# A change to a kernel

A Trainium2 kernel in raw Bass. Each change is traced through the code before it is run; then its result is given, and at the end why.

## The inputs

From the reference program:

~~~python
D_MODEL = 1024
BATCH = 1
SEQ = 512
DEPTH = 2
HEAD_DIM = 64
N_HEADS = D_MODEL // HEAD_DIM
SB_HEADS = N_HEADS // 2
NSA_HEADS = N_HEADS - SB_HEADS
NSA_KV_GROUPS = 2
FOX_HEADS = N_HEADS
CMP_LEN = 32
CMP_STRIDE = 16
SEL_LEN = 64
SEL_TOP = 16
WINDOW = 512
N_BRANCH = 3
Q_BLOCK = 128
ROPE_THETA = 500000.0
ROT_DIM = HEAD_DIM // 4
D_FF = 256 * ((8 * D_MODEL // 3 + 255) // 256)
CONV_WIDTH = 3
NORM_EPS = 1e-6
N_EVEN = (DEPTH + 1) // 2
N_ODD = DEPTH // 2
SB_W = SB_HEADS * HEAD_DIM
NSA_QW = NSA_HEADS * HEAD_DIM
NSA_KVW = NSA_KV_GROUPS * HEAD_DIM
EVEN_SPLITS = (SB_W, SB_W, SB_W, NSA_QW) + (NSA_KVW,) * 6 + (NSA_HEADS * N_BRANCH,)
EVEN_IN = sum(EVEN_SPLITS)
FOX_W = FOX_HEADS * HEAD_DIM
ODD_SPLITS = (FOX_W, FOX_W, FOX_W, FOX_HEADS)
ODD_IN = sum(ODD_SPLITS)
DEPTH_2 = 1
CTX_LEN = 256
GRID_W = 64
NA_HEADS = 8
NA_WIDTH = NA_HEADS * HEAD_DIM
NA_WIN_ROWS = 8
NA_WIN_COLS = 16
GM_GROUPS = 8
GM_CHUNK = 128
GM_WIDTH = D_MODEL // 2
PEER_HEADS = 8
EPS = 1e-6
def setup_inputs(seed=0):
    out = dict(first_inputs(seed))
    for name, value in second_inputs(seed + 1).items():
        if name != "x":
            out[name + "_2"] = value
    return out
def setup_inputs(seed=0):
    import zlib
    import numpy as np
    out = dict(_drawn_inputs(seed))
    spreads = {}
    factors = {'attn_norm': 2.957,
     'ev_cmp_pos_k': 8.0,
     'ffn_conv_b': 3.838,
     'final_norm': 2.691,
     'ctx_2': 6.579,
     'c_ctx_2': 4.355,
     'ada_b_2': 3.747,
     'norm1_g_2': 8.0,
     'norm2_g_2': 192.842,
     'na_rpb_2': 200.0,
     'gm_ln_g_2': 64.0,
     'gm_bs_2': 34.594,
     'w_proj_a_2': 2.861,
     'final_g_2': 178.181}
    for name, (base, spread) in spreads.items():
        noise = np.random.default_rng([zlib.crc32(name.encode()), seed]).standard_normal(out[name].shape)
        drawn = base * np.exp(spread * noise) if base else spread * noise
        out[name] = jnp.asarray(drawn.astype(out[name].dtype))
    for name, factor in factors.items():
        out[name] = (out[name] * factor).astype(out[name].dtype)
    return out
~~~

## The kernel

This version passes the check below. Parts that the changes do not touch are left out, as marked.

~~~python
import itertools
from contextlib import ExitStack
import numpy as np
import concourse.bass as bass
from concourse import mybir
F32 = mybir.dt.float32
F32R = mybir.dt.float32r
U32 = mybir.dt.uint32
ALU = mybir.AluOpType
ACT = mybir.ActivationFunctionType
AX = mybir.AxisListType
P = 128
D = 1024
KT = D // P
# ... lines 15 to 27 left out
N_ADA = 6 * KT
# ... lines 29 to 32 left out
TD = T - P
# ... lines 34 to 42 left out
for _name, _n in (("attn_norm", 16), ("ffn_norm", 16), ("final_norm", 8), ("norm1", 8), ("norm2", 8),
                  ("final_g", 8), ("conv_w", 2 * 3 * FFT), ("conv_b", 2 * FFT), ("b_f", 1), ("ada_b", N_ADA),
# ... lines 45 to 50 left out
for _name, _n in (("cos", T), ("sin", T), ("cos_cmp", 32), ("sin_cmp", 32), ("perm", P), ("ident", P),
# ... lines 52 to 62 left out
    def next(self, *event):
        self.n += self.step
        if event:
            self.marks[event] = self.n
        return self.sem, self.step
    def mark(self, *event):
        self.marks[event] = self.n
    def here(self):
        return self.sem, self.n
    def at(self, *event):
        return self.sem, self.known[event] if self.known else 1
# ... lines 74 to 78 left out
    def at(self, u):
        name, n = self.known.get(u, ("act_done", 1))
        return self.signals[name].sem, n
def program(nc, io, table):
    top = ExitStack()
    te, ve, sc, gp, sy = nc.tensor, nc.vector, nc.scalar, nc.gpsimd, nc.sync
# ... lines 85 to 92 left out
    def sb(stack, name, shape, dt=F32):
        return stack.enter_context(nc.sbuf_tensor(name, shape, dt))
    bank = [top.enter_context(nc.psum_tensor(f"bank{b}", [P, 512], F32)) for b in range(8)]
    lin = bank[0:2]
# ... lines 97 to 106 left out
    ident = sb(top, "ident", [P, P])
    ones = sb(top, "ones", [P, P])
    mod = sb(top, "mod", [P, N_ADA, 2])
    scaled_g = sb(top, "scaled_g", [P, 3, KT])
    sums = sb(top, "sums", [P, 2 * T])
    acc, nv = sums[:, 0:T], sums[:, T:2 * T]
# ... lines 113 to 115 left out
    def col(name, k=0, n=1):
        return cols[:, COLS[name] + k:COLS[name] + k + n]
    def tabs(name, n):
        return io["tabs"][:, TABS[name]:TABS[name] + n]
# ... lines 120 to 135 left out
    def fetch_weights(U):
        for u in U:
# ... lines 138 to 140 left out
            sy.dma_start(w_raw[s][:, 0:width(u)], io[src][fetched[src]]).then_inc(*w_in[s].next(u))
# ... lines 142 to 151 left out
    def split_hi(u):
        if u < n_units:
# ... lines 154 to 157 left out
            sc.activation(w_hi[s][:, 0:n], w_raw[raw_slot[u]][:, 0:n], ACT.Copy).then_inc(*w_hi_made.next(u))
    def split_lo(u):
        if u < n_units:
            s, n = u % 2, width(u)
            ve.wait_ge(*w_hi_made.at(u))
            ve.tensor_tensor(w_lo[s][:, 0:n], w_raw[raw_slot[u]][:, 0:n], w_hi[s][:, 0:n], ALU.subtract).then_inc(*w_lo_made.next(u))
    def split_lo_pool(u):
        if u < n_units:
            s, n = u % 2, width(u)
            gp.wait_ge(*w_hi_made.at(u))
            gp.tensor_tensor(w_lo[s][:, 0:n], w_raw[raw_slot[u]][:, 0:n], w_hi[s][:, 0:n], ALU.subtract).then_inc(*w_lo_made.next(u))
    def unit(u, groups, ready=None):
# ... lines 170 to 174 left out
        for low in (False, True):
            if low:
                te.wait_ge(*w_lo_made.at(u))
            for out, blocks in groups:
                for k, (w, hi, lo) in enumerate(blocks):
# ... lines 180 to 182 left out
                    for wt, moving in (((wl, hi),) if low else ((wh, hi), (wh, lo))):
                        m = te.matmul(out, wt, moving, start=(not low and k == 0 and moving is hi), stop=(low and k == len(blocks) - 1))
# ... lines 185 to 204 left out
    def loaded(name):
        return signal(name, 16)
    cols_in, ident_in = loaded("cols_in"), loaded("ident_in")
    x_in = [loaded(f"x_in{j}") for j in range(4)]
    def inputs(name, gain):
        sc.dma_start(cols[:, :], io["cols"]).then_inc(*cols_in.next("in"))
        for j in range(4):
            sc.dma_start(x[:, 2 * j:2 * j + 2, :], io["x"][:, 2 * j:2 * j + 2, :]).then_inc(*x_in[j].next("in"))
        sc.dma_start(ident[:, :], tabs("ident", P)).then_inc(*ident_in.next("in"))
# ... lines 214 to 224 left out
        ve.wait_ge(*ident_in.at("in"))
        add_squares_pool(name)
        ended("inputs")
    def parts_scalar(name, k, gain):
        sc.activation(h_hi[:, k, :], x[:, k, :], ACT.Identity, scale=gain(k)).then_inc(*act.next("h hi", name, k))
    def parts_vector(name, k, gain):
        ve.wait_ge(*act.at("h hi", name, k))
        ve.scalar_tensor_tensor(h_lo[:, k, :], x[:, k, :], gain(k), h_hi[:, k, :], ALU.mult, ALU.subtract).then_inc(*dve.next("h", name, k))
# ... lines 233 to 236 left out
    def add_squares_pool(name):
        gp.memset(acc[:, :], 0.0).then_inc(*pool.next())
        for k in range(KT):
            gp.wait_ge(*act.at("square", name, k))
            gp.wait_ge(*pool.here())
            gp.tensor_tensor(acc[:, :], acc[:, :], hf[k % 2][:, :], ALU.add).then_inc(*pool.next("squares", name, k))
# ... lines 243 to 256 left out
    def rstd_scalar(name):
# ... lines 258 to 260 left out
        sc.activation(ny[:, :], t_bank[1][:, :], ACT.Copy).then_inc(*act.next(name, "rstd"))
    def inverse_root(name, v, t, y):
# ... lines 263 to 269 left out
        ve.scalar_tensor_tensor(y, t, 1.5, y, ALU.add, ALU.mult).then_inc(*dve.next(name, "y"))
        ve.wait_ge(*dve.here())
    def diagonal(diag, y, n=TT):
        return ve.tensor_tensor(diag[:, 0:n * P].rearrange("p (j q) -> p j q", q=P), ident[:, :].unsqueeze(1).to_broadcast([P, n, P]),
                                y.unsqueeze(2).to_broadcast([P, n, P]), ALU.mult)
    def rstd_vector(name):
        ve.wait_ge(*pe.at(name, "sum"))
        ve.tensor_scalar(stat[:, 0:4], t_bank[0][:, 0:4], 1.0 / D, EPS, ALU.mult, ALU.add).then_inc(*dve.next())
# ... lines 278 to 290 left out
    def shifted_scalar(name, k, hi, n, shift):
        sc.wait_ge(*dve.at(name, "scaled", k))
        sc.activation(hi[:, k, :], hf[k % 2][:, 0:n], ACT.Identity, bias=shift(k)).then_inc(*act.next(name, "hi", k))
    def shifted_vector(name, src, rows, hi, lo, n, gain, shift):
        for k in range(KT + 1):
# ... lines 296 to 299 left out
            if k:
                ve.wait_ge(*act.at(name, "hi", k - 1))
                ve.scalar_tensor_tensor(lo[:, k - 1, :], hf[(k - 1) % 2][:, 0:n], shift(k - 1), hi[:, k - 1, :], ALU.add, ALU.subtract).then_inc(*dve.next("h", name, k - 1))
# ... lines 303 to 322 left out
    def norm_out(name, before, squares, gain, store):
# ... lines 324 to 327 left out
        def scalar():
# ... lines 329 to 331 left out
            for k in range(1, KT, 2):
                sc.wait_ge(*dve.at(name, "x", k))
                sc.dma_start(io["out"][:, k - 1:k + 1, :], x[:, k - 1:k + 1, :]).then_inc(*store.next("out", k))
# ... lines 335 to 345 left out
    def twin_norm(name, ctx_name, before, squares, cx, hc_hi, hc_lo):
# ... lines 347 to 374 left out
        def scalar():
# ... lines 376 to 380 left out
            sc.activation(ny[:, :], s_bank[1][:, :], ACT.Copy).then_inc(*act.next("final", "rstd"))
# ... lines 382 to 386 left out
        def vector():
            after(ve, before)
            ve.tensor_tensor(both_g, col("final_norm", 0, KT), scaled_g[:, 0, :], ALU.mult).then_inc(*dve.next())
            ve.wait_ge(*pe.at(name, "sum"))
            ve.tensor_scalar(v[:, 0:6], t_bank[0][:, 0:6], 1.0 / D, EPS, ALU.mult, ALU.add).then_inc(*dve.next())
# ... lines 392 to 396 left out
            ve.tensor_scalar(v[:, 6:10], v[:, 6:10], EPS, None, ALU.add).then_inc(*dve.next())
# ... lines 398 to 408 left out
        def gpsimd():
            gp.wait_ge(*act.at("final", "rstd"))
            for k in range(KT):
                gp.wait_ge(*dve.at(name, "scaled", k))
                gp.tensor_scalar(x[:, k, :], x[:, k, :], col("final_norm", k), None, ALU.mult).then_inc(*pool.next())
# ... lines 414 to 428 left out
    def out_vector(name, U, then=None, gain=None, by=None):
        for n, u in enumerate(U):
            split_lo(u + 1)
            ve.wait_ge(*w_used.at(u))
            if by is None:
                ve.tensor_tensor(x[:, n, :], lin[u % 2][:, :], x[:, n, :], ALU.add).then_inc(*dve.next(name, "x", n))
            else:
                ve.scalar_tensor_tensor(x[:, n, :], lin[u % 2][:, :], by(n), x[:, n, :], ALU.mult, ALU.add).then_inc(*dve.next(name, "x", n))
# ... lines 437 to 439 left out
    def out_proj(name, before, hi, lo, then, gain=None, by=None):
        U = take(KT)
        blocks = [(k, hi[:, k, :], lo[:, k, :]) for k in range(KT)]
# ... lines 443 to 458 left out
    def turn(vT, s, tiles):
        for j in range(tiles):
            m = te.transpose(s[:, j * P:(j + 1) * P], vT[:, j * P:(j + 1) * P], ident[:, :])
        return m
    def turned(v_nat, s, tiles):
        return sc.activation(v_nat, s[:, 0:tiles * P].rearrange("p (j d) -> p j d", j=tiles), ACT.Copy)
# ... lines 465 to 480 left out
    def nsa(norm_name, st, o_hi, o_lo):
        names = ("gates", "k_cmp", "v_cmp", "k_sel", "k_win", "v_sel", "v_win")
        U, UQ = dict(zip(names, take(7))), take(4)
# ... lines 484 to 492 left out
        vals = [sb(st, f"v_branch{b}", [P, TT, P]) for b in range(2)]
        raw = sb(st, "nsa_raw", [P, T])
        ta = sb(st, "rope_a", [P, T])
        tb = sb(st, "rope_b", [P, T])
        q = [sb(st, f"nsa_q{s}", [P, T]) for s in range(2)]
# ... lines 498 to 504 stand in the diff
        cw = [sb(first, f"cmp_w{n}", [P, CMP_LEN, DH]) for n in range(2)]
        made = {n: sb(first, f"made_{n}", [24 if n == "gates" else P, T]) for n in names}
        blk = [sb(first, f"cmp_blocks{n}", [P, CMP_LEN, 32]) for n in range(2)]
        k_rows = sb(first, "k_cmp_rows", [32, P])
# ... lines 509 to 516 stand in the diff
        def rope_vector(name, dst, src, n, c, s, scratch):
            ve.wait_ge(*dve.here())
            ve.tensor_tensor(ta[:, 0:n], src, c, ALU.mult).then_inc(*dve.next())
            ve.wait_ge(*pe.at("rope", name))
            ve.tensor_tensor(tb[:, 0:n], scratch, s, ALU.mult).then_inc(*dve.next("rope", name))
            ve.wait_ge(*dve.here())
            ve.tensor_tensor(dst, ta[:, 0:n], tb[:, 0:n], ALU.add).then_inc(*dve.next("roped", name))
        def first_tensor():
# ... lines 525 to 538 left out
            te.wait_ge(*ident_in.at("in"))
            for j in range(TT):
                m = te.transpose(x_bank[:, j * 32:j * 32 + 24], made["gates"][:, j * P:(j + 1) * P], ident[0:24, 0:24])
# ... lines 542 to 547 left out
            te.transpose(x_bank[:, 0:N_CMP], k_rows[0:N_CMP, :], ident[0:N_CMP, 0:N_CMP]).then_inc(*pe.next("turned", "k rows"))
# ... lines 549 to 561 left out
            run(h_unit(UQ[0]))
# ... lines 563 to 565 left out
        def first_scalar():
            sc.dma_start(tab[:, :], io["tabs"][:, TABS["cos"]:TABS["cos"] + 2 * T + 64 + P]).then_inc(*tab_in.next("in"))
            sc.dma_start(neg[:, :], tabs("causal_neg", P)).then_inc(*neg_in.next("in"))
            sc.dma_start(cneg[:, :, :], tabs("cmp_neg", TT * 32).rearrange("p (t c) -> p t c", t=TT)).then_inc(*cneg_in.next("in"))
            for n in range(2):
                sc.dma_start(cw[n][:, :, :], io["cmp_w"][n]).then_inc(*cw_in[n].next("in"))
# ... lines 572 to 577 left out
            sc.activation(silu[:, :, :], col("c", 0, 16).rearrange("p (k c) -> p k c", c=2), ACT.Sigmoid).then_inc(*act.next("sigmoid c"))
# ... lines 579 to 581 left out
            split_hi(UQ[0] + 1)
# ... lines 583 to 586 left out
        def first_vector():
# ... lines 588 to 593 left out
            def blocks(n, name):
                ve.wait_ge(*dve.at("made", name))
                for half in range(2):
                    pe_cols = col("pe_v" if n else "pe_k", 16 * half, 16)
                    ve.tensor_tensor(blk[n][:, 16 * half:16 * half + 16, 0:N_CMP],
                                     made[name][:, 16 * half:16 * half + 496].rearrange("p (c s) -> p s c", s=16),
                                     pe_cols.unsqueeze(2).to_broadcast([P, 16, N_CMP]), ALU.add).then_inc(*dve.next())
# ... lines 601 to 605 left out
            take_made("gates")
            split_lo(U["k_sel"])
            take_made("k_cmp")
            blocks(0, "k_cmp")
            ve.wait_ge(*pe.at("turned", "gates"))
# ... lines 611 to 617 stand in the diff
            for hh in range(2):
                ve.tensor_copy(k_rows[0:N_CMP, head_rows(hh)], o_banks[hh][0:N_CMP, 256:256 + DH]).then_inc(*dve.next("k rows"))
            split_lo(U["v_sel"])
            take_made("k_sel")
            ve.wait_ge(*pe.at("turned", "k rows"))
# ... lines 623 to 632 left out
            split_lo(UQ[0])
            take_made("v_sel")
            rope_vector("k_win", keys[1][:, :], made["k_win"][:, :], T, cos, sin, t_bank[1][:, :])
            split_lo(UQ[1])
            take_made("v_win")
            ve.wait_ge(*w_used.at(UQ[0]))
            scaled(raw[:, :], lin[UQ[0] % 2][:, :]).then_inc(*dve.next("raw", 0))
            bank_of.taken(UQ[0], dve)
            ve.wait_ge(*dve.here())
# ... lines 642 to 667 stand in the diff
            ve.tensor_tensor(mod[:, 12 * p:12 * p + 12, :], lin[UQ[p] % 2][:, 256:280].rearrange("p (n c) -> p n c", c=2), bias,
                             ALU.add).then_inc(*dve.next("mod", p))
            bank_of.taken(UQ[p], dve)
        slots = 4 * TT * 3
        def place(g):
            m, b = divmod(g, 3)
            p, i = divmod(m, TT)
            return m, b, p, i, (N_CMP if b == 0 else (i + 1) * P)
        def tensor():
            query = None
            for g in range(slots + 3):
# ... lines 679 to 683 left out
                if g % 12 == 0 and p < 3:
                    query = h_unit(UQ[p + 1])
                for hh in range(2):
                    rows = head_rows(hh)
                    if g < slots:
# ... lines 689 to 693 left out
                        te.matmul(s_bank[hh][:, 0:w], q[p % 2][rows, i * P:(i + 1) * P], key[rows, 0:w], start=True, stop=True).then_inc(*pe.next("nsa scores", hh, g))
                    if g >= 3:
                        m2, b2, p2, i2, w2 = place(g - 3)
                        te.wait_ge(*dve.at("nsa probs", hh, g - 3))
                        for j in range(0, w2, P):
# ... lines 699 to 708 stand in the diff
                        te.wait_ge(*dve.at("raw", p + 1))
                        rope_tensor(p + 1, raw[:, :], lin[UQ[p + 1] % 2][:, :])
                if g >= 3:
                    for hh in range(2):
                        rows = head_rows(hh)
                        out = o_banks[p2 % 2][rows, i2 * P:(i2 + 1) * P]
                        te.wait_ge(*act.at("nsa moved", hh, g - 3))
                        if b2 == 0:
                            if i2 == 0 and p2 >= 2:
                                te.wait_ge(*dve.at("nsa out", p2 - 2))
                            t = te.matmul(out, vc[0:N_CMP, rows], PT[hh][0][0:N_CMP, 0, :], start=True, stop=False)
                        else:
# ... lines 721 to 726 stand in the diff
                m, b, p, i, w = place(g)
                if g >= 3:
                    m2, b2, p2, i2, w2 = place(g - 3)
                    for hh in range(2):
                        n = min(P, w2)
                        sc.wait_ge(*pe.at("nsa turned", hh, g - 3))
                        if g >= 6:
                            sc.wait_ge(*pe.at("nsa sums", hh, g - 6))
                        sc.activation(PT[hh][b2][0:n, 0:(w2 + P - 1) // P, :], t_bank[hh][0:n, 0:max(w2, P)].rearrange("p (j q) -> p j q", q=P),
                                      ACT.Copy).then_inc(*act.next("nsa moved", hh, g - 3))
                if g < slots:
                    for hh in range(2):
                        k = 4 * b
                        sc.wait_ge(*dve.at("nsa max", hh, g))
                        if g >= 6:
                            sc.wait_ge(*pe.at("nsa turned", hh, g - 6))
                        sc.activation(Pm[hh][m % 2][b][:, 0:w], s_bank[hh][:, 0:w], ACT.Exp, bias=small[hh][:, k + 1:k + 2], scale=SCALE,
# ... lines 744 to 749 stand in the diff
                    sc.activation(o_hi[:, 4 + p2, :], o_banks[p2 % 2][:, :], ACT.Copy).then_inc(*act.next("nsa out", p2))
        def vector():
            ve.wait_ge(*neg_in.at("in"))
            ve.wait_ge(*cneg_in.at("in"))
            for g in range(slots + 3):
                m, b, p, i, w = place(g)
                if 0 < g <= slots and g % 2 == 0:
                    ada_rows(g // 2 - 1)
                if g < slots:
                    for hh in range(2):
# ... lines 760 to 762 left out
                        ve.tensor_tensor(part, part, cneg[:, i, 0:w] if b == 0 else neg[:, :], ALU.add).then_inc(*dve.next())
# ... lines 764 to 771 left out
                    if p < 3 and g % 12 == 2:
                        split_lo(UQ[p + 1] + 1)
                    if p < 3 and g % 12 == 9:
                        ve.wait_ge(*w_used.at(UQ[p + 1]))
                        ve.wait_ge(*dve.here())
                        scaled(raw[:, :], lin[UQ[p + 1] % 2][:, :]).then_inc(*dve.next("raw", p + 1))
                    if p < 3 and g % 12 == 10:
                        rope_vector(p + 1, q[(p + 1) % 2][:, :], raw[:, :], T, cos, sin, lin[UQ[p + 1] % 2][:, :])
                        bank_of.taken(UQ[p + 1], dve)
                if g and g % 12 == 0:
                    ada_vector(g // 12 - 1)
                if g >= 3 and (g - 3) % 12 == 11:
                    p2 = (g - 3) // 12
                    ve.wait_ge(*act.at("nsa out", p2))
                    ve.tensor_tensor(o_lo[:, 4 + p2, :], o_banks[p2 % 2][:, :], o_hi[:, 4 + p2, :], ALU.subtract).then_inc(*dve.next("nsa out", p2))
            ve.wait_ge(*dve.here())
            for s in range(3):
                chunk, c, name = ((1, 0, "norm1"), (1, 1, "norm1"), (4, 0, "norm2"))[s]
# ... lines 790 to 799 stand in the diff
        ended("nsa projections")
        tensor()
        scalar()
        vector()
        gpsimd()
# ... lines 805 to 833 left out
    def stick(before, st, o_hi, o_lo):
# ... lines 835 to 842 left out
        strict_in, tri_in = loaded("strict_in"), loaded("tri_in")
# ... lines 844 to 848 left out
        def place(m):
            p, n = divmod(m, TT)
            lo = T - (n + 1) * P
            return p, n, slice(lo, T), slice(lo + P, T), slice(lo, lo + P)
        def tensor():
            after(te, before)
            run(pair_tensor(U[0], buffers, "sb", 0))
            for m in range(steps + 1):
# ... lines 857 to 859 left out
                    more = pair_tensor(U[p + 1], buffers, "sb", p + 1) if p < 3 else iter(())
# ... lines 861 to 880 left out
                if m:
                    for hh in range(2):
# ... lines 883 to 890 left out
                        t.then_inc(*pe.next("sb sums", hh, m - 1))
                run(more, 2 if n < TT - 1 else 1 << 30)
        def scalar():
# ... lines 894 to 898 left out
            for m in range(steps + 1):
# ... lines 900 to 922 left out
                if m and n == 0:
                    p2 = p - 1
                    sc.wait_ge(*pe.at("sb sums", 1, m - 1))
                    sc.activation(o_hi[:, p2, :], o_bank[:, :], ACT.Copy).then_inc(*act.next("sb out", p2))
        def vector():
            after(ve, before)
            run(pair_vector(U[0], buffers, 0, "sb", 0))
            for m in range(steps + 1):
# ... lines 931 to 933 left out
                for hh in range(2):
                    if m:
# ... lines 936 to 938 left out
                        ve.tensor_tensor(l2[:, w2], t_bank[hh][:, w2], l2[:, w2], ALU.add).then_inc(*dve.next("sb sum", hh, m - 1))
                for hh in range(2):
                    if m < steps:
                        ve.wait_ge(*act.at("sb abs", hh, m))
                        if m >= 2:
                            ve.wait_ge(*pe.at("sb sums", hh, m - 2))
                        ve.tensor_scalar(ls[hh][m % 2][:, w], s_bank[hh][:, w], SCALE, 0.0, ALU.mult, ALU.min).then_inc(*dve.next("sb min", hh, m))
                run(more, 1)
                if m < steps:
                    for hh in range(2):
# ... lines 949 to 951 left out
                        ve.tensor_tensor(l[:, w], l[:, w], tt[hh][:, w], ALU.subtract).then_inc(*dve.next("sb less", hh, m))
# ... lines 953 to 955 left out
                        ve.scalar_tensor_tensor(kk[:, w], s_bank[hh][:, w], -SCALE, l[:, w], ALU.mult, ALU.add).then_inc(*dve.next("sb keep", hh, m))
                run(more, 1 if n < TT - 1 else 1 << 30)
                if m and n == 0:
                    p2 = p - 1
                    ve.wait_ge(*act.at("sb out", p2))
                    ve.tensor_tensor(o_lo[:, p2, :], o_bank[:, :], o_hi[:, p2, :], ALU.subtract).then_inc(*dve.next("sb out", p2))
        def gpsimd():
            after(gp, before)
            gp.wait_ge(*strict_in.at("in"))
            for m in range(steps + 1):
                p, n, w, behind, diag = place(m)
                old = (m - 1) % 2
                for hh in range(2):
                    if m:
                        p2, n2, w2, behind2, diag2 = place(m - 1)
                        gp.wait_ge(*pe.at("sb after", hh, m - 1))
                        if n2:
                            gp.tensor_copy(rest[hh][:, diag2], lk[hh][old][:, diag2]).then_inc(*pool.next())
                            gp.tensor_tensor(rest[hh][:, behind2], rest[hh][:, behind2], lk[hh][old][:, behind2], ALU.add).then_inc(*pool.next("sb rest", hh, m - 1))
# ... lines 975 to 989 left out
    def ffn(layer, norm_name, before, st, then, gain=None):
# ... lines 991 to 1008 left out
        def scalar():
            for half, (U, V) in enumerate(halves):
                for f in range(FFH):
# ... lines 1012 to 1019 left out
                    bias = col("conv_b", layer * FFT + half * FFH + f)
                    sc.wait_ge(*dve.at(name, "conv", half, f))
                    sc.activation(cv[1][:, :], cv[0][:, :], ACT.Silu, bias=bias).then_inc(*act.next(name, "silu", half, f))
                    sc.wait_ge(*dve.at(name, "gated", half, f))
                    sc.activation(g_hi[:, f, :], gf[:, :], ACT.Copy).then_inc(*act.next(name, "g hi", half, f))
# ... lines 1025 to 1028 left out
                else:
                    for n, u in enumerate(V):
# ... lines 1031 to 1036 left out
                        sc.activation(hf[1][:, :], x[:, n, :], ACT.Square, scale=col("final_norm", n)).then_inc(*act.next("twin square", n))
        def vector():
            for half, (U, V) in enumerate(halves):
                for f in range(FFH):
                    ua, ub = U[2 * f], U[2 * f + 1]
                    tap = [col("conv_w", (layer * 3 + n) * FFT + half * FFH + f) for n in range(3)]
# ... lines 1043 to 1058 left out
                    ve.scalar_tensor_tensor(cv[1][:, :], a_in[:, 1:T + 1], tap[1], cv[0][:, :], ALU.mult, ALU.add).then_inc(*dve.next())
                    ve.wait_ge(*dve.here())
                    ve.scalar_tensor_tensor(cv[0][:, :], a_in[:, 2:T + 2], tap[2], cv[1][:, :], ALU.mult, ALU.add).then_inc(*dve.next(name, "conv", half, f))
# ... lines 1062 to 1064 left out
                    ve.wait_ge(*act.at(name, "silu", half, f))
                    ve.wait_ge(*dve.here())
                    ve.tensor_tensor(gf[:, :], bn[:, :], cv[1][:, :], ALU.mult).then_inc(*dve.next(name, "gated", half, f))
                    ve.wait_ge(*act.at(name, "g hi", half, f))
                    ve.tensor_tensor(g_lo[:, f, :], gf[:, :], g_hi[:, f, :], ALU.subtract).then_inc(*dve.next(name, "g", half, f))
# ... lines 1070 to 1073 left out
        def gpsimd():
# ... lines 1075 to 1082 left out
            for k in range(KT):
                gp.wait_ge(*act.at("square", then, k))
                gp.wait_ge(*pool.here())
                gp.tensor_tensor(acc[:, :], acc[:, :], hf[0][:, :], ALU.add).then_inc(*pool.next("squares", then, k))
                gp.wait_ge(*act.at("twin square", k))
                gp.tensor_tensor(nv[:, :], nv[:, :], hf[1][:, :], ALU.add).then_inc(*pool.next("twin squares", k))
# ... lines 1089 to 1093 left out
    def fox(norm_name, before, st, o_hi, o_lo):
# ... lines 1095 to 1102 left out
        neg_in = loaded("fx_neg_in")
# ... lines 1104 to 1111 left out
        def tensor():
# ... lines 1113 to 1117 left out
            for m in range(steps + 1):
                p, i = divmod(m, TT)
# ... lines 1120 to 1135 left out
                for hh in range(2):
                    if m:
                        p2, i2 = divmod(m - 1, TT)
                        was = Pm[hh][(m - 1) % 2]
                        te.wait_ge(*dve.at("fx probs", hh, m - 1))
                        for j in range(i2 + 1):
                            t = te.transpose(t_bank[hh][:, j * P:(j + 1) * P], was[:, j * P:(j + 1) * P], ident[:, :])
                        t.then_inc(*pe.next("fx turned", hh, m - 1))
                run(more, 2)
                for hh in range(2):
                    rows = head_rows(hh)
                    if m:
# ... lines 1148 to 1153 left out
                        t.then_inc(*pe.next("fx sums", hh, m - 1))
                run(more, 3 if i < TT - 1 else 1 << 30)
        def scalar():
# ... lines 1157 to 1164 left out
            sc.activation(t1[:, :], z[:, :], ACT.Abs, bias=col("b_f")).then_inc(*act.next("fx abs"))
# ... lines 1166 to 1173 left out
            for m in range(steps + 1):
                p, i = divmod(m, TT)
# ... lines 1176 to 1178 left out
                if m:
                    p2, i2 = divmod(m - 1, TT)
                    for hh in range(2):
                        sc.wait_ge(*pe.at("fx turned", hh, m - 1))
                        sc.activation(PT[hh][(m - 1) % 2][:, 0:i2 + 1, :], t_bank[hh][:, 0:(i2 + 1) * P].rearrange("p (j q) -> p j q", q=P),
                                      ACT.Copy).then_inc(*act.next("fx moved", hh, m - 1))
# ... lines 1185 to 1192 left out
                if m and i == 0:
                    sc.wait_ge(*pe.at("fx sums", 1, m - 1))
                    sc.activation(o_hi[:, p2, :], o_banks[p2 % 2][:, :], ACT.Copy).then_inc(*act.next("fx out", p2))
        def vector():
# ... lines 1197 to 1210 left out
            ve.tensor_scalar(z[:, :], z[:, :], col("b_f"), 0.0, ALU.add, ALU.min).then_inc(*dve.next())
            ve.wait_ge(*act.at("fx log"))
            ve.wait_ge(*dve.here())
            ve.tensor_tensor(z[:, :], z[:, :], t1[:, :], ALU.subtract).then_inc(*dve.next())
# ... lines 1215 to 1217 left out
            ve.tensor_tensor_scan(cum[:, :], t1[:, :], z[:, :], 0.0, ALU.mult, ALU.add).then_inc(*dve.next())
# ... lines 1219 to 1228 left out
            for m in range(steps + 1):
                p, i = divmod(m, TT)
# ... lines 1231 to 1233 left out
                if m < steps:
                    for hh in range(2):
                        rows, S, c = head_rows(hh), s_bank[hh], 4 * (m % 2)
                        if i == 0:
# ... lines 1238 to 1240 left out
                            ve.tensor_scalar(row[p % 2][rows, :], cum[rows, :], ident[rows, hh * DH + h:hh * DH + h + 1], None, ALU.mult).then_inc(*dve.next("fx row", hh, p))
                        ve.wait_ge(*pe.at("fx scores", hh, m))
                        ve.tensor_tensor(S[:, i * P:(i + 1) * P], S[:, i * P:(i + 1) * P], neg[:, :], ALU.add).then_inc(*dve.next())
# ... lines 1244 to 1252 left out
                if m and i == 0:
                    p2 = p - 1
                    ve.wait_ge(*act.at("fx out", p2))
                    ve.tensor_tensor(o_lo[:, p2, :], o_banks[p2 % 2][:, :], o_hi[:, p2, :], ALU.subtract).then_inc(*dve.next("fx out", p2))
# ... lines 1257 to 1260 left out
    def neighbour(norm_name, before, st, y_hi, y_lo, hc_hi, hc_lo):
# ... lines 1262 to 1271 left out
        win_in = loaded("win_in")
        bias_in = [loaded(f"na_bias_in{s}") for s in range(2)]
# ... lines 1274 to 1292 left out
        def pair_scalar_ctx(p):
# ... lines 1294 to 1296 left out
            sc.dma_start(bias[s][:, :, :], io["bias"][p].rearrange("p (d c) -> p d c", c=DH)).then_inc(*bias_in[s].next(p))
            for n, dst in enumerate((q[s], k[s], vT)):
# ... lines 1299 to 1304 left out
                sc.activation(dst[:, 0:T], lin[u % 2][:, :], ACT.Copy).then_inc(*act.next("na", "qkv"[n], p))
                if n:
                    sc.activation(dst[:, T:NK], x_bank[:, (n - 1) * CTX:n * CTX], ACT.Copy).then_inc(*act.next("na ctx", n, p))
# ... lines 1308 to 1315 left out
        def pair_vector_ctx(p):
# ... lines 1317 to 1323 left out
            ve.tensor_tensor(bias[s][:, :, :], bias[s][:, :, :], win[:, :].unsqueeze(1).to_broadcast([P, 28, DH]), ALU.add).then_inc(*dve.next("na bias", p))
            ve.wait_ge(*dve.here())
        def tensor():
            run(pair_tensor_ctx(0))
            for m in range(steps + 1):
                p, i = divmod(m, TT)
# ... lines 1330 to 1343 left out
                if m:
                    p2, i2 = divmod(m - 1, TT)
                    for hh in range(2):
# ... lines 1347 to 1351 left out
                        for j in range(TT):
                            te.transpose(t_bank[hh][:, j * P:(j + 1) * P], was[:, j * P:(j + 1) * P], ident[:, :])
                        for j in range(CTT):
                            t = te.transpose(s_bank[hh][:, j * P:(j + 1) * P], was[:, T + j * P:T + (j + 1) * P], ident[:, :])
                        t.then_inc(*pe.next("na turned", hh, m - 1))
                    run(more, 4)
                    for hh in range(2):
# ... lines 1359 to 1364 left out
                        t.then_inc(*pe.next("na sums", hh, m - 1))
                run(more, 4 if i < TT - 1 else 1 << 30)
        def scalar():
# ... lines 1368 to 1371 left out
            for m in range(steps + 1):
                p, i = divmod(m, TT)
                if i == 0:
                    more = pair_scalar_ctx(p + 1) if p < 3 else iter(())
                if m < steps:
                    for hh in range(2):
# ... lines 1378 to 1380 left out
                        sc.activation(Pm[hh][m % 2][:, T:NK], t_bank[hh][:, 0:CTX], ACT.Copy, scale=SCALE).then_inc(*act.next("na ctx scores", hh, m))
                run(more, 1)
                if m:
                    for hh in range(2):
                        sc.wait_ge(*pe.at("na turned", hh, m - 1))
                        if m >= 2:
                            sc.wait_ge(*pe.at("na sums", hh, m - 2))
                        sc.activation(PT[hh][:, 0:TT, :], t_bank[hh][:, :].rearrange("p (j q) -> p j q", q=P), ACT.Copy).then_inc(*act.next())
                        sc.activation(PT[hh][:, TT:NKT, :], s_bank[hh][:, 0:CTX].rearrange("p (j q) -> p j q", q=P), ACT.Copy).then_inc(*act.next("na moved", hh, m - 1))
# ... lines 1390 to 1396 left out
                if m and i == 0:
                    p2 = p - 1
                    sc.wait_ge(*pe.at("na sums", 1, m - 1))
                    sc.activation(y_hi[:, p2, :], o_bank[:, :], ACT.Copy).then_inc(*act.next("na out", p2))
        def vector():
# ... lines 1402 to 1404 left out
            for m in range(steps + 1):
                p, i = divmod(m, TT)
                if i == 0:
                    more = pair_vector_ctx(p + 1) if p < 3 else iter(())
                if m < steps:
                    for hh in range(2):
# ... lines 1411 to 1414 left out
                        ve.scalar_tensor_tensor(scores[:, 0:T], s_bank[hh][:, :], SCALE, bias[p % 2][:, e0:e0 + 8, :].rearrange("p d c -> p (d c)"),
                                                ALU.mult, ALU.add).then_inc(*dve.next("na scores", hh, m))
# ... lines 1417 to 1428 left out
                if m and i == 0:
                    p2 = p - 1
                    ve.wait_ge(*act.at("na out", p2))
                    ve.tensor_tensor(y_lo[:, p2, :], o_bank[:, :], y_hi[:, p2, :], ALU.subtract).then_inc(*dve.next("na out", p2))
# ... lines 1433 to 1436 left out
    def gating(before, st, y_hi, y_lo):
# ... lines 1438 to 1445 left out
        ws_in, bs_in = loaded("ws_in"), loaded("bs_in")
# ... lines 1447 to 1451 left out
        def tensor():
# ... lines 1453 to 1462 left out
            for n in range(TT):
                if n >= 2:
                    te.wait_ge(*act.at("vn", n - 2))
                for k in range(CT):
                    m = te.transpose(t_bank[n % 2][:, k * P:(k + 1) * P], gv[:, k, n * P:(n + 1) * P], ident[:, :])
# ... lines 1468 to 1479 left out
        def scalar():
            after(sc, before)
            sc.dma_start(wsT[:, :, :], io["ws"]).then_inc(*ws_in.next("in"))
            sc.dma_start(bs[:, :, :], io["bs"]).then_inc(*bs_in.next("in"))
# ... lines 1484 to 1509 left out
            for n in range(TT):
                sc.wait_ge(*pe.at("gv turned", n))
                sc.activation(vn[:, n, :], t_bank[n % 2][:, :], ACT.Copy).then_inc(*act.next("vn", n))
            for k in range(CT):
                sc.wait_ge(*dve.at("gm mixed", k))
                sc.activation(y_hi[:, k, :], mix[k % 2][:, :], ACT.Copy).then_inc(*act.next("gm hi", k))
        def vector():
# ... lines 1517 to 1523 left out
            for k in range(CT):
                ve.tensor_tensor(gv[:, k, :], gv[:, k, :], mean[:, :], ALU.subtract).then_inc(*dve.next("gm centred", k))
# ... lines 1526 to 1528 left out
            ve.tensor_scalar(nv[:, :], bank[3][:, :], 1.0 / (CT * P), EPS, ALU.mult, ALU.add).then_inc(*dve.next())
            inverse_root("gm", nv[:, :], acc[:, :], ny[:, :])
            for k in range(CT):
                ve.scalar_tensor_tensor(gv[:, k, :], gv[:, k, :], col("ln_g", k), ny[:, :], ALU.mult, ALU.mult).then_inc(*dve.next())
# ... lines 1533 to 1536 left out
            for k in range(CT):
                t = mix[k % 2]
                ve.wait_ge(*pe.at("mixed", k))
                ve.tensor_tensor(t[:, :].rearrange("p (n q) -> p n q", n=TT), s_bank[k % 2][:, :].rearrange("p (n q) -> p n q", n=TT),
                                 bs[:, k, :].unsqueeze(1).to_broadcast([P, TT, P]), ALU.add).then_inc(*dve.next("gm biased", k))
# ... lines 1542 to 1761 left out
                ve.tensor_reduce(r[:, 2, :], o3[1], AX.X, ALU.add).then_inc(*dve.next("slots", i))
# ... lines 1763 to 1936 left out
        e_parts = [[sb(st, f"e_{n}{b}", [P, KT, TD], F32R) for n in ("hi", "lo")] for b in range(2)]
# ... lines 1938 to 2169 left out
    with ExitStack() as st:
        o_hi = sb(st, "o_hi", [P, KT, T], F32R)
        o_lo = sb(st, "o_lo", [P, KT, T], F32R)
# ... lines 2173 to 2179 left out
    with ExitStack() as st:
        o_hi = sb(st, "fo_hi", [P, KT, T], F32R)
        o_lo = sb(st, "fo_lo", [P, KT, T], F32R)
# ... lines 2183 to 2209 left out
    with ExitStack() as st:
# ... lines 2211 to 2214 left out
        slots = [sb(s1, n, [P, TD]) for n in ("gT", "iT", "jT", "less_g", "less_i")]
# ... lines 2216 to 2277 left out
def layout(a):
# ... lines 2279 to 2289 left out
    rows = [wo[0:512]] + [wo[512 + h * DH:512 + (h + 1) * DH] for p in range(4) for h in (p, p + 4)]
# ... lines 2291 to 2316 left out
    rows = {"u_rows": a["peer_u_2"][0].reshape(-1, D), "v_rows": a["peer_v_2"][0].reshape(-1, D)}
    ada = a["ada_w_2"][0].reshape(KT, P, -1, 256).transpose(2, 1, 0, 3)
# ... lines 2319 to 2352 left out
def build(nc, shapes, table):
    io = {n: nc.dram_tensor(f"in_{n}", v, F32, kind="ExternalInput").ap() for n, v in shapes.items()}
    io["out"] = nc.dram_tensor("out_y", (P, KT, T), F32, kind="ExternalOutput").ap()
# ... lines 2356 to 2368 left out
~~~

## The check

Each version is built for the chip and then run in the instruction-level simulator with its race detector on. The run must end, and the outputs must be finite and agree with the reference within bounds. A version can fail by a data race, a semaphore race, a deadlock, NaN or inf, wrong values, a read of memory that it has not written, or a refusal by the build. The simulator fills memory that was never written with NaN and refuses most reads of bytes that still belong to an earlier tile.

## Change 1, to the kernel above

~~~diff
--- before.py
+++ after.py
@@ -498,7 +498,9 @@
         widths = (32, T, T)
         small = [sb(st, f"nsa_small{hh}", [P, 12]) for hh in range(2)]
         silu = sb(st, "silu_c", [P, KT, 2])
-        ada_in = [loaded(f"ada_in{b}") for b in range(2)]
+        silu4 = sb(st, "silu_parts", [P, KT, 4], F32R)
+        fold = sb(st, "ada_fold", [4, 2])
+        ada_in = [loaded(f"ada_in{b}") for b in range(4)]
         tab_in, neg_in, cneg_in = loaded("rope_in"), loaded("nsa_neg_in"), loaded("cmp_neg_in")
         cw_in = [loaded(f"cmp_w_in{n}") for n in range(2)]
         first = ExitStack()
@@ -509,8 +511,9 @@
         k_cols = sb(first, "k_cmp_cols", [P, 32])
         first.close()
         Pm = [[[sb(st, f"nsa_p{hh}{m}{b}", [P, w]) for b, w in enumerate(widths)] for m in range(2)] for hh in range(2)]
-        ada_w = [sb(st, f"ada_w{b}", [P, KT, 256]) for b in range(2)]
-        rows_of = [sb(st, f"ada_rows{b}", [2, 256]) for b in range(2)]
+        ada_w = [sb(st, f"ada_w{b}", [P, 4, 256]) for b in range(4)]
+        rows_of = [sb(st, f"ada_rows{b}", [4, 256]) for b in range(2)]
+        ada_hi, ada_lo = [[o[:, 2 * b:2 * b + 2, :].rearrange("p u (c n) -> p (u c) n", n=256) for b in range(2)] for o in (o_hi, o_lo)]
         PT = [[sb(st, f"nsa_pt{hh}{b}", [P, (w + P - 1) // P, P]) for b, w in enumerate(widths)] for hh in range(2)]
         def rope_tensor(name, src, scratch):
             te.matmul(scratch, perm, src, start=True, stop=True).then_inc(*pe.next("rope", name))
@@ -611,7 +614,13 @@
             ve.tensor_copy(gates[:, :, :], x_bank[:, 0:P].rearrange("p (j c) -> p j c", j=TT)[:, :, 0:24]).then_inc(*dve.next("gates"))
             split_lo(U["k_win"])
             ve.wait_ge(*act.at("sigmoid c"))
-            ve.tensor_tensor(silu[:, :, :], silu[:, :, :], col("c", 0, 16).rearrange("p (k c) -> p k c", c=2), ALU.mult).then_inc(*dve.next("silu"))
+            ve.tensor_tensor(silu[:, :, :], silu[:, :, :], col("c", 0, 16).rearrange("p (k c) -> p k c", c=2), ALU.mult).then_inc(*dve.next())
+            ve.wait_ge(*dve.here())
+            ve.tensor_copy(silu4[:, :, 0:2], silu[:, :, :]).then_inc(*dve.next())
+            ve.wait_ge(*dve.here())
+            ve.tensor_tensor(silu4[:, :, 2:4], silu[:, :, :], silu4[:, :, 0:2], ALU.subtract).then_inc(*dve.next())
+            ve.wait_ge(*ident_in.at("in"))
+            ve.tensor_tensor(fold[:, :], ident[0:4, 0:2], ident[0:4, 2:4], ALU.add).then_inc(*dve.next("silu"))
             take_made("v_cmp")
             blocks(1, "v_cmp")
             ve.wait_ge(*pe.at("compressed", "k_cmp"))
@@ -642,26 +651,36 @@
             rope_vector(0, q[0][:, :], raw[:, :], T, cos, sin, t_bank[0][:, :])
         def ada_tensor(g):
             k, half = divmod(g, 2)
-            sums = lin[UQ[k // 6] % 2][0:2, 0:256]
-            if half == 0:
-                te.wait_ge(*ada_in[k % 2].at(k))
-                if k % 6:
-                    te.wait_ge(*dve.at("ada rows", k - 1))
-            for c in range(4 * half, 4 * half + 4):
-                m = te.matmul(sums, silu[:, c, :], ada_w[k % 2][:, c, :], start=(c == 0), stop=(c == KT - 1))
-            if half:
-                m.then_inc(*pe.next("ada", k))
+            sums = lin[UQ[k // 6] % 2][0:4, 0:256]
+            if half == 0 and k % 6:
+                te.wait_ge(*dve.at("ada rows", k - 1))
+            te.wait_ge(*act.at("ada hi", g))
+            for c in range(4):
+                te.matmul(sums, silu4[:, 4 * half + c, :], ada_hi[g % 2][:, c, :], start=(half == 0 and c == 0), stop=False)
+            te.wait_ge(*pool.at("ada lo", g))
+            for c in range(4):
+                m = te.matmul(sums, silu4[:, 4 * half + c, :], ada_lo[g % 2][:, c, :], start=False, stop=(half == 1 and c == 3))
+            m.then_inc(*pe.next("ada", g))
+        def ada_scalar(g):
+            if g < slots:
+                sc.wait_ge(*ada_in[g % 4].at(g))
+                if g >= 2:
+                    sc.wait_ge(*pe.at("ada", g - 2))
+                sc.activation(ada_hi[g % 2], ada_w[g % 4][:, :, :], ACT.Copy).then_inc(*act.next("ada hi", g))
+        def ada_pool(g):
+            gp.wait_ge(*act.at("ada hi", g))
+            gp.tensor_tensor(ada_lo[g % 2], ada_w[g % 4][:, :, :], ada_hi[g % 2], ALU.subtract).then_inc(*pool.next("ada lo", g))
         def ada_turn(k):
             te.wait_ge(*dve.at("ada rows", k))
             at = 256 + 4 * (k % 6)
             for n in range(2):
-                m = te.matmul(lin[UQ[k // 6] % 2][:, at + 2 * n:at + 2 * n + 2], rows_of[k % 2][:, n * P:(n + 1) * P], ident[0:2, 0:2], start=True, stop=True)
+                m = te.matmul(lin[UQ[k // 6] % 2][:, at + 2 * n:at + 2 * n + 2], rows_of[k % 2][:, n * P:(n + 1) * P], fold[:, :], start=True, stop=True)
             m.then_inc(*pe.next("ada turned", k))
         def ada_rows(k):
-            ve.wait_ge(*pe.at("ada", k))
+            ve.wait_ge(*pe.at("ada", 2 * k + 1))
             if k >= 2:
                 ve.wait_ge(*pe.at("ada turned", k - 2))
-            ve.tensor_copy(rows_of[k % 2][:, :], lin[UQ[k // 6] % 2][0:2, 0:256]).then_inc(*dve.next("ada rows", k))
+            ve.tensor_copy(rows_of[k % 2][:, :], lin[UQ[k // 6] % 2][0:4, 0:256]).then_inc(*dve.next("ada rows", k))
         def ada_vector(p):
             ve.wait_ge(*pe.at("ada turned", 6 * p + 5))
             bias = col("ada_b", 12 * p, 12).unsqueeze(2).to_broadcast([P, 12, 2])
@@ -699,10 +718,8 @@
                             n = min(P, w2 - j)
                             t = te.transpose(t_bank[hh][0:n, j:j + P], Pm[hh][m2 % 2][b2][:, j:j + n], ident[:, :])
                         t.then_inc(*pe.next("nsa turned", hh, g - 3))
-                if 0 < g <= slots and g % 2 == 0:
+                if 2 < g <= slots and g % 2 == 0:
                     ada_turn(g // 2 - 1)
-                for n in range(2) if g == 1 else (g,) if 1 < g < slots else ():
-                    ada_tensor(n)
                 if g < slots and p < 3:
                     run(query, 1)
                     if g % 12 == 10:
@@ -721,6 +738,12 @@
                             for j in range(i2 + 1):
                                 t = te.matmul(out, vals[b2 - 1][:, j, rows], PT[hh][b2][:, j, :], start=False, stop=(b2 == 2 and j == i2))
                         t.then_inc(*pe.next("nsa sums", hh, g - 3))
+                if g in (1, 2):
+                    ada_tensor(g - 1)
+                if g == 2:
+                    ada_turn(0)
+                if 2 <= g < slots:
+                    ada_tensor(g)
         def scalar():
             after(sc, "nsa projections")
             for g in range(slots + 3):
@@ -744,6 +767,8 @@
                                       accum_out=small[hh][:, k + 2:k + 3]).then_inc(*act.next("nsa exp", hh, g))
                     if p < 3 and g % 12 == 1:
                         split_hi(UQ[p + 1] + 1)
+                for n in range(2) if g == 0 else (g + 1,):
+                    ada_scalar(n)
                 if g >= 3 and (g - 3) % 12 == 11:
                     p2 = (g - 3) // 12
                     sc.wait_ge(*pe.at("nsa sums", 1, g - 3))
@@ -790,10 +815,16 @@
                 ve.scalar_tensor_tensor(scaled_g[:, s, :], mod[:, chunk * KT:(chunk + 1) * KT, c], 1.0, col(name, 0, KT), ALU.add, ALU.mult).then_inc(*dve.next("scaled_g"))
         def gpsimd():
             after(gp, "nsa projections")
-            for k in range(N_ADA // 2):
-                if k >= 2:
-                    gp.wait_ge(*pe.at("ada", k - 2))
-                gp.dma_start(ada_w[k % 2][:, :, :], io["ada_w"][k]).then_inc(*ada_in[k % 2].next(k))
+            def ada_fetch(g):
+                if g < slots:
+                    k, half = divmod(g, 2)
+                    gp.dma_start(ada_w[g % 4][:, :, :], io["ada_w"][k].rearrange("p k n -> p (k n)")[:, 1024 * half:1024 * half + 1024]).then_inc(*ada_in[g % 4].next(g))
+            for g in range(4):
+                ada_fetch(g)
+            for g in range(slots):
+                ada_pool(g)
+                gp.wait_ge(*pool.here())
+                ada_fetch(g + 4)
         first_tensor()
         first_scalar()
         first_vector()
~~~

### Trace

1. Hunks in order.
 - Hunk 1: adds `silu4` [P, 8, 4] F32R and `fold` [4, 2]; `ada_in` goes from 2 to 4 semaphores.
 - Hunk 2: `ada_w` becomes four [P, 4, 256] tiles instead of two [P, 8, 256], `rows_of` gets 4 partitions, and `ada_hi`/`ada_lo` are views of chunks 0 to 3 of `o_hi`/`o_lo`.
 - Hunk 3: three vector instructions and an ident wait after silu.
 - Hunk 4: `ada_tensor` is a split product into `lin[..][0:4, 0:256]`; adds `ada_scalar` and `ada_pool`; `ada_turn` uses `fold`; `ada_rows` waits for event 2k+1.
 - Hunks 5 and 6: move `ada_tensor` to the slot's end, with slots 1 and 2 special.
 - Hunk 7: `ada_scalar` in the scalar loop.
 - Hunk 8: gpsimd fetches halves and makes the low parts.

2. Space. `ada_w` is 2 x 8192 = 16384 bytes per partition before and 4 x 4096 = 16384 after. `rows_of` stays 1 KiB per partition each. `silu4` adds 128 bytes and `fold` 8. Growth is small, and the total cannot be formed.

3. Shapes of the views. `o_hi[:, 2b:2b+2, :]` is [P, 2, 512]; "p u (c n) -> p (u c) n" with n=256 gives [P, 4, 256]. The strides are u=512 and c=256, so the merge is a single step. b=0 covers chunks 0 and 1, b=1 covers 2 and 3. This nsa writes its own results with `o_hi[:, 4 + p2, :]`, chunks 4 to 7, so there is no overlap inside the function.

4. Does another writer own chunks 0 to 3? `stick` writes `o_hi[:, p2, :]`. The call order is left out, but `stick` takes `before` and no norm name while `nsa` takes the norm and no `before`, which indicates nsa first. Then the scalar write in stick follows `sc.wait_ge(*pe.at("sb sums", 1, m - 1))`. Matmuls complete in program order by the Trainium skill's TensorE page, so every ada read is finished by then. The `o_lo` write waits on "sb out", behind the same chain. The gpsimd writes of `ada_lo` were awaited by TensorE before those reads.

5. Silu. The product increments, `ve.wait_ge(*dve.here())` follows, the copy rounds to `silu4[:, :, 0:2]`, another wait follows, and the subtraction writes columns 2:4. Each same-engine read after write has its wait. `fold` reads ident after `ident_in`. Row 0 of `fold` is [1,0]+[0,0], row 1 is [0,1]+[0,0], row 2 is [0,0]+[1,0], row 3 is [0,0]+[0,1]. So `fold` adds row 2 to row 0 and row 3 to row 1, which is hi plus lo for each of the two c columns. Both inputs start at partition 0.

6. Does TensorE see `silu4` and `fold`? `ada_tensor` has no wait on "silu". `ada_tensor(0)` waits for "ada hi" 0, and ACT entered `scalar()` through `after(sc, "nsa projections")`, recorded by `ended` after `first_vector`. The body of `ended` is left out. The name "silu" moved to the last added instruction, so any wait under that name covers all of them.

7. Matmul operands. Stationary `silu4[:, c, :]` is [128, 4] F32R, moving `ada_hi[..][:, c, :]` is [128, 256] F32R, output 4 x 256 fp32 is 1 KiB inside one bank. `ada_hi` is written by an ACT copy and `ada_lo` by a gpsimd subtraction, the same forms as `w_hi` and `split_lo_pool`. No gpsimd operand is in PSUM. `ada_turn` contracts 4 partitions: rows [4, 128] against fold [4, 2], output [128, 2], all F32.

8. Accumulation bits. Group k is `start` at half 0, c 0, then fifteen matmuls without it, spread over two slots. A `start=True` in the same bank between the halves would clear the bits, by the PSUM page of the Trainium skill. `ada_turn` is such a matmul, over all four quadrants of that bank. Trips:
 - g=1: `ada_tensor(0)`.
 - g=2: turn is skipped by `2 < g`; the end runs `ada_tensor(1)`, `ada_turn(0)`, `ada_tensor(2)`.
 - g=3: `ada_tensor(3)`.
 - g=4: `ada_turn(1)`, later `ada_tensor(4)`.
 - g=47: `ada_tensor(47)`; g=48: `ada_turn(23)`.
 Every turn falls between groups. The query unit and rope use `lin[UQ[p + 1] % 2]`, the other bank since UQ is consecutive. The group stays intact.

9. Bank conflicts. `ada_rows(k)` waits for "ada" 2k+1, the last matmul of group k. The next TensorE write there is `ada_turn(k)`, which waits "ada rows" k; `ada_tensor(2k+2)` waits for it too when its k%6 is nonzero. At g=12, k=6 moves to the other bank, whose last reader is the rope on VectorE at slot 10. The score wait for that rope is in left-out lines 689 to 693, ahead of `ada_tensor(12)` in the same slot; the move only made it later. `ada_vector(0)` at slot 12 follows turn 5, and the release still goes through `bank_of.taken`.

10. Buffers across engines. `ada_scalar(g)` writes `ada_hi[g % 2]` after "ada" g-2, whose event sits on the last low matmul, so both views are free. `ada_pool(g)` waits "ada hi" g and inherits that order for `ada_lo`. `ada_fetch(g + 4)` overwrites `ada_w[g % 4]` after `pool.here()`, which is the subtraction of g, itself after the ACT read. Loads 0 and 4 share `ada_in[0]`, but 4 is issued only after ACT passed load 0, so one DMA is in flight per semaphore.

11. Can a cycle form? Scalar slot 0 makes hi 0 and 1 with no TensorE wait. Scalar slot 1 makes hi 2, waiting "ada" 0, which is TensorE slot 1. TensorE slot 2: `ada_tensor(1)` needs hi 1; turn 0 needs rows 0 from vector slot 2, which needs "ada" 1, just issued; `ada_tensor(2)` needs hi 2. Scalar slot 2 needs "nsa max" 2, behind rows 0 on VectorE, again only "ada" 1. Middle, g=20: vector starts with rows 9, needing "ada" 19 from slot 19; scalar then makes hi 21, needing "ada" 19; TensorE slot 20 ends with "ada" 20, needing hi 20 from scalar slot 19. Each edge points to an earlier position. Last: scalar g=46 makes 47, g=47 asks for 48 and is cut by `g < slots`; `ada_fetch` is cut likewise. No cycle appears.

12. The DMA shapes. The destination `ada_w[g % 4][:, :, :]` is [128, 4, 256] and the source slice is [128, 1024]. Elements and order agree: columns 1024*half onward are k-tiles 4*half to 4*half+3, matching `silu4[:, 4 * half + c, :]`. Other DMAs here, such as `cneg`, rearrange the DRAM side to the tile's shape. Whether the builder insists on equal ranks is not shown, and the Trainium skill does not say. This stays an open risk of a refusal, not a finding.

13. Precision. Products hi and lo of the weight against both silu parts give all four terms, added by `fold`; the loss is the rounding of the remainders, as in the kernel's other split products.

14. Weighing. No fault was followed to a failure. The riskiest new access is the reuse of `ada_hi` and `ada_lo`, closed by `sc.wait_ge(*pe.at("ada", g - 2))`; every turn falls between accumulation groups. The remaining doubt is the rank mismatch of the DMA at the build. A pass is forecast.

Verdict before the run: it passes the check (chance of passing: 80 in 100).

### Result

The version passed the check. It also gave the right result on a Trainium2 chip.

## Why change 1 passed

A near version deadlocked:

~~~text
DeadlockException: Deadlock detected!
simulate(): machine quiescent with 60 timeline(s) still parked — deadlock:
  core 0 I-2144: parked on SemWait { wait: SyncWait { sync_type: semaphore, id: 100, ant_name: Some("pe_done"), wait_mode: sem_ge_imm, wait_value: Some(17), wait_reg: None }, receive_overhead_ns: 8 }
  core 0 I-2898: parked on SemWait { wait: SyncWait { sync_type: semaphore, id: 102, ant_name: Some("act_done"), wait_mode: sem_ge_imm, wait_value: Some(28), wait_reg: None }, receive_overhead_ns: 7 }
[cut]
~~~

From that version to this one:

~~~diff
--- before.py
+++ after.py
@@ -719,8 +719,6 @@
                             t = te.transpose(t_bank[hh][0:n, j:j + P], Pm[hh][m2 % 2][b2][:, j:j + n], ident[:, :])
                         t.then_inc(*pe.next("nsa turned", hh, g - 3))
-                if 0 < g <= slots and g % 2 == 0:
+                if 2 < g <= slots and g % 2 == 0:
                     ada_turn(g // 2 - 1)
-                for n in range(2) if g == 1 else (g,) if 1 < g < slots else ():
-                    ada_tensor(n)
                 if g < slots and p < 3:
                     run(query, 1)
@@ -741,11 +739,14 @@
                                 t = te.matmul(out, vals[b2 - 1][:, j, rows], PT[hh][b2][:, j, :], start=False, stop=(b2 == 2 and j == i2))
                         t.then_inc(*pe.next("nsa sums", hh, g - 3))
+                if g in (1, 2):
+                    ada_tensor(g - 1)
+                if g == 2:
+                    ada_turn(0)
+                if 2 <= g < slots:
+                    ada_tensor(g)
         def scalar():
             after(sc, "nsa projections")
             for g in range(slots + 3):
                 m, b, p, i, w = place(g)
-                if g == 1:
-                    ada_scalar(0)
-                    ada_scalar(1)
                 if g >= 3:
                     m2, b2, p2, i2, w2 = place(g - 3)
@@ -767,5 +768,6 @@
                     if p < 3 and g % 12 == 1:
                         split_hi(UQ[p + 1] + 1)
-                ada_scalar(g + 2)
+                for n in range(2) if g == 0 else (g + 1,):
+                    ada_scalar(n)
                 if g >= 3 and (g - 3) % 12 == 11:
                     p2 = (g - 3) // 12
~~~

The start-up is where the new chain could most easily close on itself. `ada_scalar(2)` waits on `pe.at("ada", 0)`; that event comes from `ada_tensor(0)`, which waits on `act.at("ada hi", 0)`, so ACT must make hi 0 before it waits for "ada" 0.

In the near version the unconditional `ada_scalar(g + 2)` already runs at g=0. ACT then waits for "ada" 0, while `ada_scalar(0)` and `ada_scalar(1)` stand behind it under `if g == 1:`. TensorE calls `ada_tensor(0)` in slot 1 and waits for hi 0. Each stream waits for the other.

The message shows waits parked on `pe_done` 17 and `act_done` 28. It names no event and no engine; the two semaphores fit this pair, but that these two waits are the pair is not shown.

The passing line `for n in range(2) if g == 0 else (g + 1,):` makes hi 0 and hi 1 in slot 0 with no TensorE wait. Hi 2 waits in slot 1 for "ada" 0, whose inputs are ready. In slot 2 ACT needs "ada" 1, which TensorE issues in its own slot 2 from hi 1; from slot 3 on, ACT in slot g needs "ada" g-1 from TensorE's slot g-1. The deciding rule comes from the code's waits and each engine's own instruction stream. The TensorE move alone would not break the near cycle (not run).

The trace in hindsight. Right forecast, and step 11 decided it: "Scalar slot 0 makes hi 0 and 1 with no TensorE wait", then hi 2 on "ada" 0. That is the order the near version lacks. No step that bears on the forecast is false. Step 13's likeness to the other split products is loose: `unit` forms three of the four terms and leaves out the low-by-low one, so its loss is not only rounding.

Step 4's call order, step 6's `ended` and `after`, and step 9's score wait in "left-out lines 689 to 693" rest on unprinted code. The pass supports them in the simulator without showing those lines. The result settles step 12's doubt: the builder accepts the [128, 1024] source for the [128, 4, 256] tile. Step 2's total was not formed; the build fits.

To carry over. When work for two double buffers is moved between slots of parallel engine streams, trace the first slots by hand: the stream that fills the buffers must issue the first fill of a buffer before its first wait for that buffer to be released.
